# A change to a kernel

A Trainium2 kernel in Tile for eight cores. Each change is traced through the code before it is run; then its result is given, and at the end why.

## The inputs

From the reference program:

~~~python
D_MODEL = 1024
BATCH = 1
SEQ = 512
DEPTH = 1
LRU_WIDTH = D_MODEL
LRU_BLOCKS = 8
LRU_BLOCK_W = LRU_WIDTH // LRU_BLOCKS
LRU_CONV = 4
LRU_C = 8.0
HG_EXPAND = 128
HG_HEADS = D_MODEL // HG_EXPAND
HG_KDIM = HG_HEADS * HG_EXPAND
HG_VHEAD = D_MODEL // HG_HEADS
HG_VDIM = HG_HEADS * HG_VHEAD
HG_CHUNK = 32
D_FF = 2816
FFN_CONV = 3
EPS = 1e-6
IN_SPLITS = (LRU_WIDTH, LRU_WIDTH, HG_KDIM, HG_KDIM, HG_VDIM, HG_VDIM, D_MODEL, D_MODEL)
D_IN = LRU_WIDTH * 2 + HG_KDIM * 2 + HG_VDIM * 2 + D_MODEL * 2
kernel_name = "hybrid_rglru_hgrn2_convffn"
_drawn_inputs = setup_float32
def setup_float32(seed: int = 0) -> dict:
    key = jax.random.key(0)
    ks = jax.random.split(key, 24)
    f32 = jnp.float32
    def nrm(k, shape, fan_in):
        return jax.random.normal(k, shape, f32) * (fan_in ** -0.5)
    def gain(k, shape):
        return 1.0 + 0.02 * jax.random.normal(k, shape, f32)
    def bias(k, shape):
        return 0.02 * jax.random.normal(k, shape, f32)
    u = jax.random.uniform(ks[9], (DEPTH, LRU_WIDTH), f32, 0.9, 0.999)
    s = u ** (1.0 / LRU_C)
    lru_lambda = jnp.log(s) - jnp.log1p(-s)
    return {
        "x": jax.random.normal(ks[0], (BATCH, SEQ, D_MODEL), f32),
        "norm_pre_mix": gain(ks[1], (DEPTH, D_MODEL)),
        "w_in": nrm(ks[2], (DEPTH, D_MODEL, D_IN), D_MODEL),
        "conv_a_w": nrm(ks[3], (DEPTH, LRU_CONV, LRU_WIDTH), LRU_CONV),
        "conv_a_b": bias(ks[4], (DEPTH, LRU_WIDTH)),
        "lru_wa": nrm(ks[5], (DEPTH, LRU_BLOCKS, LRU_BLOCK_W, LRU_BLOCK_W), LRU_BLOCK_W),
        "lru_ba": bias(ks[6], (DEPTH, LRU_WIDTH)),
        "lru_wx": nrm(ks[7], (DEPTH, LRU_BLOCKS, LRU_BLOCK_W, LRU_BLOCK_W), LRU_BLOCK_W),
        "lru_bx": bias(ks[8], (DEPTH, LRU_WIDTH)),
        "lru_lambda": lru_lambda,
        "hg_lb_logits": 0.1 * jax.random.normal(ks[10], (DEPTH + 1, HG_KDIM), f32),
        "hg_norm_g": gain(ks[11], (DEPTH, HG_VDIM)),
        "w_branch_a": nrm(ks[12], (DEPTH, LRU_WIDTH, D_MODEL), LRU_WIDTH),
        "w_branch_b": nrm(ks[13], (DEPTH, HG_VDIM, D_MODEL), HG_VDIM),
        "w_out": nrm(ks[14], (DEPTH, D_MODEL, D_MODEL), D_MODEL),
        "norm_post_mix": gain(ks[15], (DEPTH, D_MODEL)),
        "norm_pre_ffn": gain(ks[16], (DEPTH, D_MODEL)),
        "w_up": nrm(ks[17], (DEPTH, D_MODEL, 2 * D_FF), D_MODEL),
        "conv_f_w": nrm(ks[18], (DEPTH, FFN_CONV, 2 * D_FF), FFN_CONV),
        "conv_f_b": bias(ks[19], (DEPTH, 2 * D_FF)),
        "w_down": nrm(ks[20], (DEPTH, D_FF, D_MODEL), D_FF),
        "norm_post_ffn": gain(ks[21], (DEPTH, D_MODEL)),
    }
def setup_float32(seed=0):
    import zlib
    import numpy as np
    out = dict(_drawn_inputs(seed))
    spreads = {}
    factors = {'lru_ba': 64.0,
     'lru_bx': 44.114,
     'hg_norm_g': 4.029,
     'norm_post_mix': 3.454,
     'norm_pre_ffn': 3.422,
     'conv_f_b': 3.471,
     'norm_post_ffn': 16.291}
    for name, (base, spread) in spreads.items():
        noise = np.random.default_rng([zlib.crc32(name.encode()), seed]).standard_normal(out[name].shape)
        drawn = base * np.exp(spread * noise) if base else spread * noise
        out[name] = __import__('jax').numpy.asarray(drawn.astype(out[name].dtype))
    for name, factor in factors.items():
        out[name] = (out[name] * factor).astype(out[name].dtype)
    return out
def setup_inputs():
    return {k: jnp.asarray(v).astype(jnp.bfloat16) for k, v in setup_float32(0).items()}
~~~

## The kernel

This version passes the check below.

~~~python
import math
from concourse import mybir
import concourse.bass as bass
from concourse.libnrt import PhysicalAddress, get_dma_mask_from_physical, logical_to_physical_core_id
BF = mybir.dt.bfloat16
F32 = mybir.dt.float32
A = mybir.ActivationFunctionType
ALU = mybir.AluOpType
ET = mybir.EngineType
EPS = 1e-6
G8 = [list(range(8))]
FF = 2816
FC = FF // 8
AXES = ("core_a", "core_b", "hbm")
def input_shard_spec():
    return {
        "conv_a_w": (None, None, AXES),
        "conv_a_b": (None, AXES),
        "lru_wa": (None, AXES, None, None),
        "lru_ba": (None, AXES),
        "lru_wx": (None, AXES, None, None),
        "lru_bx": (None, AXES),
        "lru_lambda": (None, AXES),
        "hg_lb_logits": (None, AXES),
        "hg_norm_g": (None, AXES),
        "w_branch_a": (None, None, AXES),
    }
def kernel(tc, ins, outs):
    nc = tc.nc
    out = outs[0]
    with tc.sbuf_pool(name="sb", bufs=1) as sb, tc.psum_pool(name="psA", bufs=3) as pA, tc.psum_pool(
        name="psB", bufs=5
    ) as pB, tc.sbuf_pool(name="rg", bufs=15) as rg, tc.sbuf_pool(name="rb", bufs=12) as rb_:
        pid = nc.sync.partition_id()
        with tc.manual_schedule(engines={ET.PE, ET.Activation, ET.DVE, ET.Pool, ET.SP}):
            _body(nc, tc, ins, out, sb, rg, rb_, pA, pB, pid)
def _body(nc, tc, ins, out, sb, rg, rb_, pA, pB, pid):
    act, dve, pool, pe, sp = nc.scalar, nc.vector, nc.gpsimd, nc.tensor, nc.sync
    def S(name, shape, dt=F32, tag=None):
        if tag is None and dt == F32 and math.prod(shape[1:]) == 512:
            return rg.tile(shape, dt, name=name, tag="ring")
        if tag is None and dt == BF and math.prod(shape[1:]) == 512 and name not in ("ones", "att_sb", "kT0", "kT1"):
            return rb_.tile(shape, dt, name=name, tag="ringb")
        if tag is None:
            return sb.tile(shape, dt, name=name)
        return sb.tile(shape, dt, name=name, tag=tag)
    def PA(name, shape, dt=F32):
        return pA.tile(shape, dt, name=name, tag="A")
    def PB(name, shape, dt=F32):
        return pB.tile(shape, dt, name=name, tag="B")
    x = ins["x"][0]
    xt = S("xt", [128, 4, 1024], BF, tag="xt")
    ones = S("ones", [128, 512], BF)
    dve.memset(ones[:, 0:128], 1.0)
    pr = S("pr", [11, 128], BF)
    dve.memset(pr[:], 0.0)
    prgx = S("prgx", [8, 128], BF)
    act.dma_start(out=prgx[:], in_=ins["norm_pre_mix"][0].rearrange("(k p) -> k p", p=128))
    act.dma_start(out=pr[0:4, :], in_=ins["conv_a_w"][0])
    act.dma_start(out=pr[4:5, :], in_=ins["conv_a_b"][:, :])
    act.dma_start(out=pr[5:6, :], in_=ins["lru_ba"][:, :])
    act.preload_act_table_set("natural_log_exp_and_others")
    xv = x.rearrange("(i p) c -> p i c", p=128)
    for h in range(2):
        sp.dma_start(out=xt[:, :, h * 512 : h * 512 + 512], in_=xv[:, :, h * 512 : h * 512 + 512])
    w_in = ins["w_in"][0]
    wga = S("wga", [128, 8, 8, 128], BF, tag="wgt")
    wg = {g: wga[:, g] for g in range(8)}
    chain = []
    def dep(d, on, why):
        tc.add_manual_dep(
            d.ins, on.ins.name,
            mybir.DependencyInfo(mybir.DependencyClass.Sync, mybir.DependencyReason.DATA), reason=why,
        )
    def paced(dma, depth, gate=None):
        chain.append(dma)
        if depth and len(chain) > depth:
            dep(dma, chain[-1 - depth], "pace")
        if gate is not None:
            dep(dma, gate, "gate")
        return dma
    def load_w(g, h0=0, h1=8):
        paced(sp.dma_start(
            out=wg[g][:, h0:h1],
            in_=w_in[h0 * 128 : h1 * 128, bass.ds(pid * 128 + g * 1024, 128)].rearrange("(k p) c -> p k c", p=128),
        ), 0)
    load_w(0, 0, 4)
    load_w(0, 4, 8)
    load_w(3)
    lwa = S("lwa", [128, 128], BF)
    lwx = S("lwx", [128, 128], BF)
    load_w(2)
    sp.dma_start(out=lwa[:], in_=ins["lru_wa"][0, 0])
    sp.dma_start(out=lwx[:], in_=ins["lru_wx"][0, 0])
    for g in (4, 1, 5, 6, 7):
        load_w(g)
    w_a = S("w_a", [128, 8, 128], BF)
    sp.dma_start(out=w_a[:], in_=ins["w_branch_a"][0].rearrange("(k p) c -> p k c", p=128))
    xm = S("xm", [64, 1024], BF)
    sp.dma_start(out=xm[:], in_=x[bass.ds(pid * 64, 64), :])
    prc = S("prc", [8, FC], BF)
    cfw = ins["conv_f_w"][0].rearrange("t (v c) -> t v c", v=2)
    for t in range(3):
        sp.dma_start(out=prc[t * 2 : t * 2 + 2], in_=cfw[t, :, bass.ds(pid * FC, FC)])
    cfb = ins["conv_f_b"][0].rearrange("(v c) -> v c", v=2)
    sp.dma_start(out=prc[6:8], in_=cfb[:, bass.ds(pid * FC, FC)])
    w_b = S("w_b", [128, 8, 1024], BF, tag="wb")
    w_o = S("w_o", [128, 8, 1024], BF)
    for h in range(8):
        paced(sp.dma_start(out=w_b[:, h], in_=ins["w_branch_b"][0, h * 128 : h * 128 + 128]), 5)
    w_ov = ins["w_out"][0].rearrange("(k p) c -> p k c", p=128)
    def load_wo(h0, h1, gate=None):
        for h in range(h0, h1):
            k, c = slice(h % 4 * 2, h % 4 * 2 + 2), slice(h // 4 * 512, h // 4 * 512 + 512)
            paced(sp.dma_start(out=w_o[:, k, c], in_=w_ov[:, k, c]), 5, gate)
            gate = None
    load_wo(0, 2)
    w_up = S("w_up", [128, 8, 2, FC], BF, tag="wgt")
    def load_up(v, gate=None):
        for h in range(2):
            paced(sp.dma_start(
                out=w_up[:, h * 4 : h * 4 + 4, v],
                in_=ins["w_up"][0, h * 512 : h * 512 + 512, bass.ds(pid * FC + v * FF, FC)].rearrange(
                    "(k p) c -> p k c", p=128
                ),
            ), 4, gate)
            gate = None
    w_d = [S(f"w_d{j}", [128, 8, 1024], BF, tag="wb" if j == 0 else None) for j in range(3)]
    wdv = ins["w_down"][0].rearrange("(r q) c -> q r c", q=FC)
    FT = [(0, 128), (128, 128), (256, 96)]
    def load_wd(js, gate=None, h0=0, h1=4):
        for j in js:
            o, n = FT[j]
            for h in range(h0, h1):
                paced(
                    sp.dma_start(out=w_d[j][0:n, h * 2 : h * 2 + 2], in_=wdv[o : o + n, h * 2 : h * 2 + 2, :]), 3, gate
                )
                gate = None
    ident = S("ident", [128, 128], BF)
    pool.memset(ident[:], 1.0)
    pool.affine_select(
        out=ident[:], in_=ident[:], pattern=[[1, 128]], compare_op=ALU.is_equal, fill=0.0, base=0, channel_multiplier=-1
    )
    for dst, n in (
        (pr[6:7, :], ins["lru_bx"][:, :]), (pr[7:8, :], ins["lru_lambda"][:, :]), (pr[8:10, :], ins["hg_lb_logits"][:, :]),
        (pr[10:11, :], ins["hg_norm_g"][:, :]),
    ):
        pool.dma_start(out=dst, in_=n)
    pr2 = S("pr2", [24, 128], BF)
    for i, n in enumerate(("norm_post_mix", "norm_pre_ffn", "norm_post_ffn")):
        pool.dma_start(out=pr2[i * 8 : i * 8 + 8, :], in_=ins[n][0].rearrange("(k p) -> k p", p=128))
    idf = S("idf", [128, 128])
    dve.memset(ones[:, 128:512], 1.0)
    cst = S("cst", [128, 4])
    dve.memset(cst[:, 0:1], EPS)
    dve.memset(cst[:, 1:2], 1e-18)
    dve.memset(cst[:, 2:3], math.log(0.5))
    eps_b, tiny_b, lnh_b = cst[:, 0:1], cst[:, 1:2], cst[:, 2:3]
    dve.tensor_copy(idf[:], ident[:])
    att_sb = S("att_sb", [128, 512], BF)
    mask = S("mask", [128, 128], BF)
    pool.memset(mask[:], 1.0)
    pool.affine_select(
        out=mask[:], in_=mask[:], pattern=[[1, 128]], compare_op=ALU.is_ge, fill=0.0, base=0, channel_multiplier=-1
    )
    pool.memset(mask[0:64, 64:128], 0.0)
    pool.memset(att_sb[:], 0.0)
    kT = S("kT0", [128, 4, 128], BF)
    vz = [S(f"vz{e}", [128, 4, 128], BF, tag=f"vz{e}") for e in range(2)]
    for e in range(2):
        pool.memset(vz[e][(1 - e) * 64 : (2 - e) * 64], 0.0)
    xaz = S("xaz", [128, 515], BF)
    pool.memset(xaz[:, 0:3], 0.0)
    yaR = [S(f"yaR{h}", [128, 8, 256], BF) for h in range(2)]
    zaR = S("zaR", [128, 8, 64], BF, tag="zaR")
    sbR = S("sbR", [128, 8, 64], BF, tag="sbR")
    ybR = S("ybR", [128, 8, 64], BF, tag="ybR")
    h2R = [S(f"h2R{h}", [128, 8, 128], BF) for h in range(4)]
    yRs = [S(f"yR{j}", [128, 8, 64], BF, tag=f"yR{j}") for j in range(3)]
    finR = [S(f"finR{h}", [64, 8, 512], BF) for h in range(2)]
    warm = PA("warm", [128, 512])
    for i in range(28):
        pe.matmul(warm[:, 0:128], lhsT=ones[:, 0:128], rhs=ones[:, 0:128], start=True, stop=True)
    outs_ = [yaR[0][:], yaR[1][:], zaR[:], sbR[:], ybR[:], *[t[:] for t in h2R], yRs[0][:], yRs[1][:], yRs[2][0:96], finR[0][:], finR[1][:]]
    col = tc.collective(replica_groups=G8, shared_outs=outs_, sems=15)
    cc = col.__enter__()
    cs = cc.sems
    a2a_pat = dict(rearrange="R p S t -> S p R t")
    ag_pat = dict(repeat="R p f -> S p R f")
    def send_a2a(dst, src, sem):
        cc.remote_dma_broadcast_einops(dst, src, remote_sem=cs[sem], **a2a_pat)
        cc.wait_inc(cs[sem], 16, acquire=[dst])
    def send_ag(dst, src, sem):
        cc.remote_dma_broadcast_einops(dst, src, remote_sem=cs[sem], **ag_pat)
        cc.wait_inc(cs[sem], 16, acquire=[dst])
    ss = S("ss", [128, 2, 4])
    sr = S("sr", [128, 4])
    junk = S("junk", [128, 512], BF)
    junk2 = S("junk2", [128, 512], BF)
    rst = S("rst", [128, 4])
    xT = S("xT", [128, 8, 512], BF, tag="xT")
    xTp = [PB(f"xTp{c}", [128, 2, 512], BF) for c in range(4)]
    prm = S("prm", [128, 11])
    gx = S("prg", [128, 8])
    prgp = PA("prgp", [128, 8], BF)
    prp = PA("prp", [128, 11], BF)
    pe.transpose(prgp[:], prgx[:], ident[0:8, 0:8])
    dve.tensor_copy(gx[:], prgp[:])
    def square(h, i, eng):
        sl = xt[:, i, h * 512 : h * 512 + 512]
        if eng is act:
            act.activation(junk[:], sl, A.Square, accum_out=ss[:, h, i : i + 1])
        else:
            eng.scalar_tensor_tensor(
                out=junk2[:], in0=sl, scalar=1.0, in1=sl, op0=ALU.mult, op1=ALU.mult, accum_out=ss[:, h, i : i + 1]
            )
    sp_ = S("sp_", [128, 12])
    for h in range(2):
        for k in range(h * 4, h * 4 + 4):
            for i in range(4):
                pe.transpose(
                    xTp[k // 2][:, k % 2, i * 128 : (i + 1) * 128], xt[:, i, k * 128 : (k + 1) * 128], ident[:]
                )
        if h == 1:
            pe.transpose(prp[:], pr[:], ident[0:11, 0:11])
        for k in range(h * 4, h * 4 + 4):
            if k == 6:
                dve.tensor_copy(prm[:], prp[:])
            dve.tensor_scalar(
                out=xT[:, k], in0=xTp[k // 2][:, k % 2], scalar1=gx[:, k : k + 1], scalar2=None, op0=ALU.mult
            )
        for i in range(4):
            square(h, i, act if (h, i) != (1, 3) else dve)
    dve.tensor_tensor(out=sr[:], in0=ss[:, 0], in1=ss[:, 1], op=ALU.add)
    act.activation(sr[:], sr[:], A.Ln, scale=1.0 / 1024, bias=eps_b)
    act.activation(rst[:], sr[:], A.Exp, scale=-0.5)
    xas = S("xas", [128, 512])
    def proj(name, w, mids=(), src=None):
        p = PA(name, [128, 512])
        mids = dict(mids)
        for k in range(8):
            pe.matmul(p[:], lhsT=w[:, k], rhs=(xT if src is None else src)[:, k], start=k == 0, stop=k == 7)
            if k in mids:
                mids[k]()
        return p
    xa = proj("xa", wg[0])
    act.activation(xas[:], xa[:], A.Copy)
    act.activation(sp_[:, 0:1], prm[:, 7:8], A.Abs)
    act.activation(sp_[:, 1:2], sp_[:, 0:1], A.Exp, scale=-1.0)
    act.activation(sp_[:, 2:3], sp_[:, 1:2], A.Ln, bias=1.0)
    act.preload_act_table_set("exp_and_others")
    cd = S("cd", [128, 4, 128], BF, tag="cd")
    for j in range(4):
        pool.tensor_scalar(out=cd[:, j], in0=ident[:], scalar1=prm[:, j : j + 1], scalar2=1.0, op0=ALU.mult, op1=ALU.mult)
    dve.tensor_scalar(out=sp_[:, 3:4], in0=prm[:, 7:8], scalar1=-1.0, scalar2=0.0, op0=ALU.mult, op1=ALU.max)
    dve.tensor_tensor(out=sp_[:, 6:7], in0=prm[:, 8:9], in1=prm[:, 9:10], op=ALU.subtract)
    dve.tensor_scalar(out=sp_[:, 10:12], in0=prm[:, 5:7], scalar1=0.5, scalar2=None, op0=ALU.mult)
    hgn = S("hgn", [128, 1])
    dve.tensor_scalar(out=hgn[:], in0=prm[:, 10:11], scalar1=0.5, scalar2=None, op0=ALU.mult)
    dve.tensor_tensor(out=sp_[:, 3:4], in0=sp_[:, 3:4], in1=sp_[:, 2:3], op=ALU.add)
    dve.tensor_scalar(out=sp_[:, 4:5], in0=sp_[:, 3:4], scalar1=-4.0, scalar2=None, op0=ALU.mult)
    dve.tensor_scalar(out=sp_[:, 5:6], in0=sp_[:, 3:4], scalar1=4.0, scalar2=None, op0=ALU.mult)
    sc2, nsc2 = sp_[:, 4:5], sp_[:, 5:6]
    act.activation(sp_[:, 6:7], sp_[:, 6:7], A.Tanh, scale=0.5)
    rbp = PB("rbp", [128, 4, 128])
    def rbp_mm():
        for i in range(4):
            pe.matmul(
                rbp[:, i], lhsT=rst[:, i : i + 1].to_broadcast([128, 128]), rhs=idf[:], start=True, stop=True,
                skip_group_check=True,
            )
    fz = proj("fz", wg[3], {4: rbp_mm})
    rbx = S("rbx", [128, 512], tag="rbx")
    rbpf = rbp[:].rearrange("p a b -> p (a b)")
    dve.tensor_tensor(out=xaz[:, 3:515], in0=xas[:], in1=rbpf, op=ALU.mult)
    dve.tensor_copy(rbx[:], rbpf)
    fzz = S("fzz", [128, 512])
    dve.tensor_tensor(out=fzz[:], in0=fz[:], in1=rbx[:], op=ALU.mult)
    rbb = S("rbb", [128, 512], BF, tag="rbb")
    act.activation(rbb[:], rbx[:], A.Copy)
    thf = S("thf", [128, 512])
    dve.tensor_scalar(out=sp_[:, 7:8], in0=sp_[:, 6:7], scalar1=-0.25, scalar2=0.25, op0=ALU.mult, op1=ALU.add)
    dve.tensor_scalar(out=sp_[:, 8:9], in0=sp_[:, 7:8], scalar1=-1.0, scalar2=None, op0=ALU.mult)
    dve.tensor_scalar(out=sp_[:, 9:10], in0=sp_[:, 7:8], scalar1=-1.0, scalar2=1.0, op0=ALU.mult, op1=ALU.add)
    Bc, nBc, Ac = sp_[:, 7:8], sp_[:, 8:9], sp_[:, 9:10]
    xcp = PB("xcp", [128, 512])
    for j in range(4):
        pe.matmul(xcp[:], lhsT=cd[:, j], rhs=xaz[:, j : j + 512], start=j == 0, stop=j == 3)
    rp = PB("rp", [128, 512])
    ip = PB("ip", [128, 512])
    xcb = S("xcb", [128, 512], BF)
    xTn = S("xTn", [128, 8, 512], BF, tag="xt")
    def xn(eng, k):
        eng.tensor_tensor(out=xTn[:, k], in0=xT[:, k], in1=rbb[:], op=ALU.mult)
    xn(dve, 0)
    act.activation(xcb[:], xcp[:], A.Identity, bias=prm[:, 4:5])
    act.activation(thf[:], fzz[:], A.Tanh, scale=0.5)
    def ri_mm():
        pe.matmul(rp[:], lhsT=lwa[:], rhs=xcb[:], start=True, stop=True)
        pe.matmul(ip[:], lhsT=lwx[:], rhs=xcb[:], start=True, stop=True)
    q = proj("q", wg[2], {2: ri_mm})
    thr = S("thr", [128, 512])
    act.activation(thr[:], rp[:], A.Tanh, scale=0.5, bias=sp_[:, 10:11])
    a = S("a", [128, 512])
    act.activation(a[:], thr[:], A.Exp, scale=sc2, bias=sc2)
    thi = S("thi", [128, 512])
    act.activation(thi[:], ip[:], A.Tanh, scale=0.5, bias=sp_[:, 11:12])
    T = S("T", [128, 512])
    act.activation(T[:], thr[:], A.Tanh, scale=nsc2, bias=nsc2)
    act.preload_act_table_set("natural_log_exp_and_others")
    f = S("f", [128, 512])
    dve.tensor_scalar(out=f[:], in0=thf[:], scalar1=Bc, scalar2=Ac, op0=ALU.mult, op1=ALU.add)
    for k in range(1, 5):
        xn(dve, k)
    kk = S("kk", [128, 512])
    a2 = S("a2", [128, 512])
    xn(pool, 5)
    pool.tensor_scalar(out=kk[:], in0=thf[:], scalar1=nBc, scalar2=Bc, op0=ALU.mult, op1=ALU.add)
    xn(pool, 6)
    pool.tensor_tensor(out=a2[:], in0=a[:], in1=a[:], op=ALU.mult)
    xn(pool, 7)
    qz = S("qz", [128, 512])
    dve.tensor_tensor(out=qz[:], in0=q[:], in1=rbx[:], op=ALU.mult)
    uu = S("uu", [128, 512])
    dve.scalar_tensor_tensor(out=uu[:], in0=thi[:], scalar=1.0, in1=xcb[:], op0=ALU.add, op1=ALU.mult)
    dve.scalar_tensor_tensor(out=a2[:], in0=a2[:], scalar=1.0, in1=T[:], op0=ALU.add, op1=ALU.mult)
    lf = S("lf", [128, 512])
    th = [slice(0, 256), slice(256, 512)]
    for c in th:
        act.activation(lf[:, c], f[:, c], A.Ln)
    act.activation(a2[:], a2[:], A.Ln, bias=tiny_b)
    act.activation(a2[:], a2[:], A.Exp, scale=0.5, bias=lnh_b)
    v = PA("v", [128, 4, 128])
    for i in range(4):
        for k in range(8):
            pe.matmul(
                v[:, i], lhsT=xT[:, k, i * 128 : (i + 1) * 128], rhs=wg[4][:, k],
                start=(i == 0 and k == 0), stop=(i == 3 and k == 7), skip_group_check=True,
            )
    vt = S("vt", [128, 4, 128], BF)
    dve.tensor_tensor(out=vt[:], in0=v[:], in1=rst[:].unsqueeze(2).to_broadcast([128, 4, 128]), op=ALU.mult)
    for e in range(2):
        pool.tensor_copy(vz[e][e * 64 : e * 64 + 64], vt[e * 64 : e * 64 + 64])
    pool.tensor_tensor(out=uu[:], in0=uu[:], in1=a2[:], op=ALU.mult)
    Gc = S("Gc", [128, 8, 64])
    Gf = Gc[:].rearrange("p a b -> p (a b)")
    for c in th:
        dve.tensor_tensor_scan(
            out=Gf[:, c], data0=ones[:, c], data1=lf[:, c], initial=0.0 if c.start == 0 else Gf[:, 255:256],
            op0=ALU.mult, op1=ALU.add,
        )
    gd = S("gd", [128, 8, 64])
    for h in range(2):
        n = slice(h * 4, h * 4 + 4)
        dve.tensor_tensor(
            out=gd[:, n], in0=Gc[:, n], in1=Gc[:, n, 31:32].to_broadcast([128, 4, 64]), op=ALU.subtract
        )
    Ad = S("Ad", [128, 7])
    An = S("An", [128, 8])
    dve.memset(An[:, 7:8], 0.0)
    dve.tensor_tensor(out=Ad[:], in0=Gc[:, 1:8, 31], in1=Gc[:, 0:7, 31], op=ALU.subtract)
    Fi = S("Fi", [128, 512])
    Fq = S("Fq", [128, 512])
    gdf = gd[:].rearrange("p a b -> p (a b)")
    for c in th:
        act.activation(Fi[:, c], gdf[:, c], A.Exp, scale=-1.0)
    act.activation(Fq[:], gdf, A.Exp)
    act.activation(An[:, 0:7], Ad[:], A.Exp)
    act.preload_act_table_set("gelu_apprx_tanh_and_others")
    AnE = S("AnE", [128, 64, 8], tag="AnE")
    pool.tensor_copy(AnE[:], An[:].unsqueeze(1).to_broadcast([128, 64, 8]))
    ga = proj("ga", wg[1], src=xTn)
    og = proj("og", wg[5], src=xTn)
    ktb = S("ktb", [128, 512], BF)
    for c in th:
        dve.tensor_tensor(out=ktb[:, c], in0=kk[:, c], in1=Fi[:, c], op=ALU.mult)
    qtb = S("qtb", [128, 512], BF)
    pool.tensor_tensor(out=qtb[:], in0=qz[:], in1=Fq[:], op=ALU.mult)
    kTp = PB("kTp", [128, 4, 128], BF)
    att = PB("att", [128, 4, 128])
    dS = [PB(f"dS{h}", [128, 64, 8]) for h in range(2)]
    hh = S("hh", [128, 512], BF)
    def scan_h(j):
        c = th[j]
        dve.tensor_tensor_scan(
            out=hh[:, c], data0=a[:, c], data1=uu[:, c], initial=0.0 if j == 0 else hh[:, 255:256], op0=ALU.mult,
            op1=ALU.add,
        )
    def kT_mm():
        for i in range(4):
            pe.transpose(kTp[:, i], ktb[:, i * 128 : (i + 1) * 128], ident[:])
        scan_h(0)
        dve.tensor_copy(kT[:], kTp[:])
        scan_h(1)
    def att_mm():
        for i in range(4):
            c = slice(i * 128, (i + 1) * 128)
            pe.matmul(att[:, i], lhsT=ktb[:, c], rhs=qtb[:, c], start=True, stop=True, skip_group_check=True)
    def dS_mm():
        for h in range(2):
            for n in range(8):
                i, e = n // 2, n % 2
                pe.matmul(
                    dS[h][:, :, n], lhsT=kT[:, i], rhs=vz[e][:, i, h * 64 : h * 64 + 64], start=True, stop=True,
                    skip_group_check=True,
                )
    gA = proj("gA", wg[6], {0: kT_mm, 2: dS_mm, 4: att_mm}, src=xTn)
    gel = S("gel", [128, 512], BF)
    act.activation(gel[:], ga[:], A.Gelu_apprx_tanh)
    tho = S("tho", [128, 512])
    act.activation(tho[:], og[:], A.Tanh, scale=0.5)
    U = S("U", [128, 128, 8], BF)
    ya = [S(f"ya{h}", [128, 256], BF) for h in range(2)]
    for h in range(2):
        dve.tensor_tensor_scan(
            out=U[:, h * 64 : h * 64 + 64].rearrange("p e n -> p (e n)"),
            data0=dS[h][:].rearrange("p e n -> p (e n)"),
            data1=AnE[:].rearrange("p e n -> p (e n)"),
            initial=0.0, op0=ALU.add, op1=ALU.mult,
        )
        if h == 0:
            for j in range(2):
                c = slice(j * 256, j * 256 + 256)
                gate = dve.tensor_tensor(out=ya[j][:], in0=hh[:, c], in1=gel[:, c], op=ALU.mult)
                send_ag(yaR[j][:], ya[j][:], 0 if j == 0 else 10)
    attv = att_sb[:].rearrange("p (a b) -> p a b", a=4)
    act.activation(attv, att[:], A.Copy)
    pool.affine_select(
        out=attv, in_=attv, pattern=[[0, 4], [1, 128]], compare_op=ALU.is_ge, fill=0.0, base=0, channel_multiplier=-1
    )
    pool.memset(attv[0:64, :, 64:128], 0.0)
    thA = S("thA", [128, 512])
    act.activation(thA[:], gA[:], A.Tanh, scale=0.5)
    act.preload_act_table_set("natural_log_exp_and_others")
    load_wo(2, 5, gate)
    dve.scalar_tensor_tensor(out=tho[:], in0=tho[:], scalar=1.0, in1=og[:], op0=ALU.add, op1=ALU.mult)
    oT = PB("oT", [128, 512])
    sq = S("sq", [128, 512], BF)
    yn = S("yn", [128, 512])
    ssb = PB("ssb", [128, 512])
    def oT_mm():
        for i in range(4):
            pe.matmul(
                oT[:, i * 128 : (i + 1) * 128], lhsT=vt[:, i], rhs=att_sb[:, i * 128 : (i + 1) * 128],
                start=i == 0, stop=False, skip_group_check=True,
            )
        for n in range(1, 8):
            pe.matmul(
                oT[:, n * 64 : (n + 1) * 64], lhsT=U[:, :, n - 1], rhs=qtb[:, n * 64 : (n + 1) * 64],
                start=False, stop=n == 7, skip_group_check=True,
            )
        for c in th:
            act.activation(sq[:, c], oT[:, c], A.Square)
        dve.scalar_tensor_tensor(out=yn[:], in0=oT[:], scalar=hgn[:], in1=tho[:], op0=ALU.mult, op1=ALU.mult)
    def ssb_mm():
        for c in th:
            pe.matmul(
                ssb[:, c], lhsT=ones[:, 0:128], rhs=sq[:, c], start=c.start == 0, stop=c.start > 0, skip_group_check=True
            )
    xmp = PB("xmp", [128, 8, 64], BF)
    for k in range(8):
        pe.transpose(xmp[:, k], xm[:, k * 128 : (k + 1) * 128], ident[0:64, 0:64])
    pr2p = PB("pr2p", [128, 24], BF)
    pe.transpose(pr2p[:], pr2[:], ident[0:24, 0:24])
    prcp = PB("prcp", [128, 3, 8], BF)
    for j, (o, n) in enumerate(FT):
        pe.transpose(prcp[0:n, j], prc[:, o : o + n], ident[0:8, 0:8])
    gB = proj("gB", wg[7], {2: oT_mm, 5: ssb_mm}, src=xTn)
    zap = PA("zap", [128, 512])
    def zap_mm(h):
        for k in range(8):
            pe.matmul(
                zap[:, h * 256 : h * 256 + 256], lhsT=w_a[:, k], rhs=yaR[h][:, k], start=(h == 0 and k == 0),
                stop=(h == 1 and k == 7), skip_group_check=True,
            )
    zap_mm(0)
    rb = S("rb", [128, 512])
    pmc = S("pmc", [128, 3, 8])
    dve.tensor_copy(pmc[:, 0:2], prcp[:, 0:2])
    dve.tensor_copy(pmc[0:96, 2], prcp[0:96, 2])
    pm2 = S("pm2", [128, 24])
    dve.tensor_copy(pm2[:], pr2p[:])
    for c in th:
        act.activation(rb[:, c], ssb[:, c], A.Ln, scale=1.0 / 128, bias=eps_b)
    yb = S("yb", [128, 512], BF)
    for c in th:
        act.activation(rb[:, c], rb[:, c], A.Exp, scale=-0.5)
        gate = dve.tensor_tensor(out=yb[:, c], in0=yn[:, c], in1=rb[:, c], op=ALU.mult)
    act.preload_act_table_set("exp_and_others")
    thB = S("thB", [128, 512], BF)
    act.activation(thB[:], gB[:], A.Tanh, scale=0.5)
    act.preload_act_table_set("natural_log_exp_and_others")
    send_a2a(ybR[:], yb[:].rearrange("p (s t) -> p s t", s=8), 3)
    load_wo(5, 6, gate)
    send_a2a(sbR[:], thB[:].rearrange("p (s t) -> p s t", s=8), 1)
    def filler(n, name):
        p = PA(name, [128, 512])
        for i in range(n):
            pe.matmul(p[:], lhsT=ones[:, 0:128], rhs=ones[:], start=True, stop=True)
    zap_mm(1)
    g1b = pm2[:, 0:8].unsqueeze(2).to_broadcast([128, 8, 64])
    g2b = pm2[:, 8:16].unsqueeze(2).to_broadcast([128, 8, 64])
    xmb = S("xmb", [128, 8, 64], BF)
    act.activation(xmb[:], xmp[:], A.Copy)
    zaG = S("zaG", [128, 512], BF)
    gate = dve.scalar_tensor_tensor(out=zaG[:], in0=thA[:], scalar=1.0, in1=zap[:], op0=ALU.add, op1=ALU.mult)
    send_a2a(zaR[:], zaG[:].rearrange("p (s t) -> p s t", s=8), 2)
    load_wo(6, 8, gate)
    load_up(0)
    load_up(1)
    load_wd([1], h1=1)
    def mm64(name, w, rhs, order):
        ps = [PB(name + "ab"[c], [128, 4, 64]) for c in range(2)]
        for c, kh in order:
            for k in range(kh * 4, kh * 4 + 4):
                for m in range(4):
                    mm = c * 4 + m
                    pe.matmul(
                        ps[c][:, m], lhsT=w[:, k, mm * 128 : (mm + 1) * 128], rhs=rhs[:, k],
                        start=(k == 0 and m == 0), stop=(k == 7 and m == 3), skip_group_check=True,
                    )
        return ps
    zb = mm64("zb", w_b, ybR, ((0, 0), (0, 1), (1, 0), (1, 1)))
    mx2 = S("mx2", [128, 8, 64])
    mxb = S("mxb", [128, 8, 64], BF)
    hs = [slice(0, 4), slice(4, 8)]
    for c in hs:
        dve.scalar_tensor_tensor(
            out=mx2[:, c], in0=sbR[:, c], scalar=1.0, in1=zb[c.start // 4][:], op0=ALU.add, op1=ALU.mult
        )
        dve.tensor_tensor(out=mxb[:, c], in0=mx2[:, c], in1=zaR[:, c], op=ALU.add)
    o2 = mm64("o2", w_o, mxb, ((0, 0), (1, 0), (0, 1), (1, 1)))
    osq = S("osq", [128, 8, 64], BF)
    og1 = S("og1", [128, 8, 64], BF)
    for c in hs:
        act.activation(osq[:, c], o2[c.start // 4][:], A.Square)
        dve.tensor_tensor(out=og1[:, c], in0=o2[c.start // 4][:], in1=g1b[:, c], op=ALU.mult)
    def colsum(name, src):
        p = PB(name, [128, 64])
        for m in range(8):
            pe.matmul(p[:], lhsT=ones[:, 0:128], rhs=src[:, m], start=m == 0, stop=m == 7)
        return p
    p0 = colsum("p0", osq)
    r1 = S("r1", [128, 64])
    r1b = S("r1b", [128, 64], BF)
    act.activation(r1[:], p0[:], A.Ln, scale=0.25 / 1024, bias=eps_b)
    act.activation(r1b[:], r1[:], A.Exp, scale=-0.5, bias=lnh_b)
    xb = S("xb", [128, 8, 64], BF)
    xsq = S("xsq", [128, 8, 64], BF)
    for c in hs:
        dve.tensor_tensor(out=xb[:, c], in0=og1[:, c], in1=r1b[:].unsqueeze(1).to_broadcast([128, 4, 64]), op=ALU.mult)
    for c in hs:
        dve.tensor_tensor(out=xb[:, c], in0=xb[:, c], in1=xmb[:, c], op=ALU.add)
        if c.start == 0:
            act.activation(xsq[:, c], xb[:, c], A.Square)
        else:
            dve.tensor_tensor(out=xsq[:, c], in0=xb[:, c], in1=xb[:, c], op=ALU.mult)
    filler(4, "fill0")
    p1 = colsum("p1", xsq)
    def tok_stats(name, src):
        p = PB(name, [64, 1])
        for m in range(8):
            pe.matmul(p[:], lhsT=src[:, m], rhs=ones[:, 0:1], start=m == 0, stop=m == 7)
        return p
    p0t = tok_stats("p0t", osq)
    ogT = PB("ogT", [64, 1024], BF)
    for k in range(8):
        pe.transpose(ogT[:, k * 128 : (k + 1) * 128], og1[:, k], ident[:])
    filler(6, "fill1")
    r1t = S("r1t", [64, 1])
    x1 = S("x1", [64, 1024], tag="x1")
    r2 = S("r2", [128, 64])
    r2b = S("r2b", [128, 64], BF)
    act.activation(r2[:], p1[:], A.Ln, scale=1.0 / 1024, bias=eps_b)
    act.activation(r2b[:], r2[:], A.Exp, scale=-0.5)
    act.activation(r1t[:], p0t[:], A.Ln, scale=0.25 / 1024, bias=eps_b[0:64])
    act.activation(r1t[:], r1t[:], A.Exp, scale=-0.5, bias=lnh_b[0:64])
    xg = S("xg", [128, 8, 64], BF)
    for c in hs:
        dve.tensor_tensor(out=xg[:, c], in0=xb[:, c], in1=g2b[:, c], op=ALU.mult)
    act.preload_act_table_set("gelu_apprx_tanh_and_others")
    for h in range(2):
        h2 = S(f"h2{h}", [128, 4, 64], BF)
        gate = dve.tensor_tensor(
            out=h2[:], in0=xg[:, h * 4 : h * 4 + 4], in1=r2b[:].unsqueeze(1).to_broadcast([128, 4, 64]), op=ALU.mult
        )
        for j in range(2):
            send_ag(
                h2R[h * 2 + j][:], h2[:, j * 2 : j * 2 + 2].rearrange("p k t -> p (k t)"), (4, 5, 12, 13)[h * 2 + j]
            )
    load_wd([0], gate)
    load_wd([1], h0=1)
    load_wd([2], h1=3)
    for h in range(2):
        c = slice(h * 512, h * 512 + 512)
        dve.scalar_tensor_tensor(
            out=x1[:, c], in0=ogT[:, c], scalar=r1t[:], in1=xm[:, c], op0=ALU.mult, op1=ALU.add
        )
    hv = [h2R[h][:].rearrange("p r (k t) -> p r k t", k=2) for h in range(4)]
    cv = {}
    def up_mm(p, v_, j, h):
        o, n = FT[j]
        for k in range(2):
            pe.matmul(
                p[0:n], lhsT=w_up[:, h * 2 + k, v_, o : o + n], rhs=hv[h][:, :, k, :],
                start=h == 0 and k == 0, stop=h == 3 and k == 1,
            )
    def conv3(p, v_, j):
        n = FT[j][1]
        c = S(f"c{j}{v_}", [128, 512])
        act.activation(c[0:n], p[0:n], A.Identity, scale=pmc[0:n, j, 4 + v_ : 5 + v_], bias=pmc[0:n, j, 6 + v_ : 7 + v_])
        for t in (1, 0):
            s = 2 - t
            dve.scalar_tensor_tensor(
                out=c[0:n, s:], in0=p[0:n, : 512 - s], scalar=pmc[0:n, j, t * 2 + v_ : t * 2 + v_ + 1], in1=c[0:n, s:],
                op0=ALU.mult, op1=ALU.add,
            )
        cv[v_, j] = c
    def gelu(j):
        c, n = cv[0, j], FT[j][1]
        act.activation(c[0:n], c[0:n], A.Gelu_apprx_tanh)
    for j, (o, n) in enumerate(FT):
        ps = [(PA if (j, v_) in ((0, 0), (0, 1), (1, 0)) else PB)(f"up{j}{v_}", [128, 512]) for v_ in range(2)]
        for v_, h in [(v_, h) for h in range(4) for v_ in range(2)] if j == 0 else [(v_, h) for v_ in range(2) for h in range(4)]:
            up_mm(ps[v_], v_, j, h)
        conv3(ps[0], 0, j)
        conv3(ps[1], 1, j)
        gelu(j)
        y = S(f"y{j}", [128, 8, 64], BF)
        yf = y[:].rearrange("p a b -> p (a b)")
        gate = dve.tensor_tensor(out=yf[0:n], in0=cv[0, j][0:n], in1=cv[1, j][0:n], op=ALU.mult)
        send_a2a(yRs[j][0:n], y[0:n], 6 + j)
    load_wd([2], gate, 3)
    act.preload_act_table_set("natural_log_exp_and_others")
    o3 = [PB(f"o3{h}", [128, 4, 64]) for h in range(2)]
    def down(j, r, c):
        n = FT[j][1]
        for m in range(4):
            mm = c * 4 + m
            pe.matmul(
                o3[c][:, m], lhsT=w_d[j][0:n, r, mm * 128 : (mm + 1) * 128], rhs=yRs[j][0:n, r],
                start=(j == 0 and r == 0 and m == 0), stop=(j == 2 and r == 7 and m == 3), skip_group_check=True,
            )
    for j in range(3):
        for r in range(8 if j < 2 else 6):
            for c in range(2):
                down(j, r, c)
    for c in range(2):
        for r in range(6, 8):
            down(2, r, c)
    g3b = pm2[:, 16:24].unsqueeze(2).to_broadcast([128, 8, 64])
    sq3 = S("sq3", [128, 8, 64], BF)
    og3 = S("og3", [128, 8, 64], BF)
    for c in hs:
        act.activation(sq3[:, c], o3[c.start // 4][:], A.Square)
        dve.tensor_tensor(out=og3[:, c], in0=o3[c.start // 4][:], in1=g3b[:, c], op=ALU.mult)
    o3T = [PB(f"o3T{h}", [64, 512], BF) for h in range(2)]
    def o3_tr(h):
        for k in range(4):
            pe.transpose(o3T[h][:, k * 128 : (k + 1) * 128], og3[:, h * 4 + k], ident[:])
    p3 = tok_stats("p3", sq3)
    o3_tr(0)
    o3_tr(1)
    r3 = S("r3", [64, 1])
    act.activation(r3[:], p3[:], A.Ln, scale=1.0 / 1024, bias=eps_b[0:64])
    act.activation(r3[:], r3[:], A.Exp, scale=-0.5)
    fin = [S(f"fin{h}", [64, 512], BF, tag=f"fin{h}") for h in range(2)]
    for h in range(2):
        c = slice(h * 512, h * 512 + 512)
        dve.scalar_tensor_tensor(
            out=fin[h][:], in0=o3T[h][:], scalar=r3[:], in1=x1[:, c], op0=ALU.mult, op1=ALU.add
        )
    ov = out[0].rearrange("(r p) c -> p r c", p=64)
    for arm in tc.SwitchCoreId([ET.Pool, ET.SP]):
        node = arm.node_id_4
        rank = arm.logical % 8
        first = arm.logical - rank
        phys = [logical_to_physical_core_id(first + i, node, trn_type="TRN2") for i in range(8)]
        pa = PhysicalAddress.from_phys(phys[0])
        masks = [get_dma_mask_from_physical(p, phys[0]) for p in phys]
        engines = [bin(m).count("1") for m in masks]
        for h in range(2):
            cc.remote_dma(
                finR[h][:, rank], fin[h][:], remote_sem=cs[9 if rank < 4 else 11 + 3 * h], pid=pa.pnc, routing_id=pa.rid,
                dma_engine_mask=masks[rank],
            )
        if rank == 0:
            cc.wait_inc(cs[9], 2 * sum(engines[0:4]), acquire=[finR[0][:, 0:4], finR[1][:, 0:4]])
            for h in range(2):
                cc.wait_inc(cs[11 + 3 * h], sum(engines[4:8]), acquire=[finR[h][:, 4:8]])
            for h in range(2):
                sp.dma_start(out=ov[:, 0:4, h * 512 : h * 512 + 512], in_=finR[h][:, 0:4])
            for h in range(2):
                sp.dma_start(out=ov[:, 4:8, h * 512 : h * 512 + 512], in_=finR[h][:, 4:8])
    col.__exit__(None, None, None)
~~~

## The check

Each version is built for the chip and then run in the instruction-level simulator with its race detector on. The run must end, and the outputs must be finite and agree with the reference within bounds. A version can fail by a data race, a semaphore race, a deadlock, NaN or inf, wrong values, a read of memory that it has not written, or a refusal by the build. The simulator fills memory that was never written with NaN and refuses most reads of bytes that still belong to an earlier tile. Tile gives a tile its slot at its first write; tiles of one tag take their slots in the order in which the code first writes them, while other ready work may be reordered; a deadlock over slots is found when the kernel is built.

## Change 1, to the kernel above

~~~diff
--- before.py
+++ after.py
@@ -96,8 +96,9 @@
         load_w(g)
     w_a = S("w_a", [128, 8, 128], BF)
     sp.dma_start(out=w_a[:], in_=ins["w_branch_a"][0].rearrange("(k p) c -> p k c", p=128))
-    xm = S("xm", [64, 1024], BF)
-    sp.dma_start(out=xm[:], in_=x[bass.ds(pid * 64, 64), :])
+    xm = S("xm", [128, 512], BF, tag="xm")
+    for h in range(2):
+        sp.dma_start(out=xm[h * 64 : h * 64 + 64], in_=x[bass.ds(pid * 64, 64), h * 512 : h * 512 + 512])
     prc = S("prc", [8, FC], BF)
     cfw = ins["conv_f_w"][0].rearrange("t (v c) -> t v c", v=2)
     for t in range(3):
@@ -177,12 +178,12 @@
     ybR = S("ybR", [128, 8, 64], BF, tag="ybR")
     h2R = [S(f"h2R{h}", [128, 8, 128], BF) for h in range(4)]
     yRs = [S(f"yR{j}", [128, 8, 64], BF, tag=f"yR{j}") for j in range(3)]
-    finR = [S(f"finR{h}", [64, 8, 512], BF) for h in range(2)]
+    finR = [S(f"finR{h}", [128, 8, 256], BF) for h in range(2)]
     warm = PA("warm", [128, 512])
     for i in range(28):
         pe.matmul(warm[:, 0:128], lhsT=ones[:, 0:128], rhs=ones[:, 0:128], start=True, stop=True)
     outs_ = [yaR[0][:], yaR[1][:], zaR[:], sbR[:], ybR[:], *[t[:] for t in h2R], yRs[0][:], yRs[1][:], yRs[2][0:96], finR[0][:], finR[1][:]]
-    col = tc.collective(replica_groups=G8, shared_outs=outs_, sems=15)
+    col = tc.collective(replica_groups=G8, shared_outs=outs_, sems=16)
     cc = col.__enter__()
     cs = cc.sems
     a2a_pat = dict(rearrange="R p S t -> S p R t")
@@ -457,9 +458,9 @@
             pe.matmul(
                 ssb[:, c], lhsT=ones[:, 0:128], rhs=sq[:, c], start=c.start == 0, stop=c.start > 0, skip_group_check=True
             )
-    xmp = PB("xmp", [128, 8, 64], BF)
-    for k in range(8):
-        pe.transpose(xmp[:, k], xm[:, k * 128 : (k + 1) * 128], ident[0:64, 0:64])
+    xmp = PB("xmp", [128, 4, 128], BF)
+    for k in range(4):
+        pe.transpose(xmp[:, k], xm[:, k * 128 : (k + 1) * 128], ident[:])
     pr2p = PB("pr2p", [128, 24], BF)
     pe.transpose(pr2p[:], pr2[:], ident[0:24, 0:24])
     prcp = PB("prcp", [128, 3, 8], BF)
@@ -501,7 +502,9 @@
     g1b = pm2[:, 0:8].unsqueeze(2).to_broadcast([128, 8, 64])
     g2b = pm2[:, 8:16].unsqueeze(2).to_broadcast([128, 8, 64])
     xmb = S("xmb", [128, 8, 64], BF)
-    act.activation(xmb[:], xmp[:], A.Copy)
+    act.activation(
+        xmb[:].rearrange("p (h k) t -> p h k t", h=2), xmp[:].rearrange("p k (h t) -> p h k t", h=2), A.Copy
+    )
     zaG = S("zaG", [128, 512], BF)
     gate = dve.scalar_tensor_tensor(out=zaG[:], in0=thA[:], scalar=1.0, in1=zap[:], op0=ALU.add, op1=ALU.mult)
     send_a2a(zaR[:], zaG[:].rearrange("p (s t) -> p s t", s=8), 2)
@@ -558,23 +561,27 @@
     filler(4, "fill0")
     p1 = colsum("p1", xsq)
     def tok_stats(name, src):
-        p = PB(name, [64, 1])
+        p = PB(name, [128, 1])
         for m in range(8):
-            pe.matmul(p[:], lhsT=src[:, m], rhs=ones[:, 0:1], start=m == 0, stop=m == 7)
+            pe.matmul(
+                p[:], lhsT=src[:, m].unsqueeze(1).to_broadcast([128, 2, 64]), rhs=ones[:, 0:1], start=m == 0, stop=m == 7
+            )
         return p
     p0t = tok_stats("p0t", osq)
-    ogT = PB("ogT", [64, 1024], BF)
-    for k in range(8):
-        pe.transpose(ogT[:, k * 128 : (k + 1) * 128], og1[:, k], ident[:])
+    def both(t):
+        return t[:].rearrange("p (h k) t -> p k h t", h=2)
+    ogT = PB("ogT", [128, 512], BF)
+    for k in range(4):
+        pe.transpose(ogT[:, k * 128 : (k + 1) * 128], both(og1)[:, k], ident[:])
     filler(6, "fill1")
-    r1t = S("r1t", [64, 1])
-    x1 = S("x1", [64, 1024], tag="x1")
+    r1t = S("r1t", [128, 1])
+    x1 = S("x1", [128, 512], tag="x1")
     r2 = S("r2", [128, 64])
     r2b = S("r2b", [128, 64], BF)
     act.activation(r2[:], p1[:], A.Ln, scale=1.0 / 1024, bias=eps_b)
     act.activation(r2b[:], r2[:], A.Exp, scale=-0.5)
-    act.activation(r1t[:], p0t[:], A.Ln, scale=0.25 / 1024, bias=eps_b[0:64])
-    act.activation(r1t[:], r1t[:], A.Exp, scale=-0.5, bias=lnh_b[0:64])
+    act.activation(r1t[:], p0t[:], A.Ln, scale=0.25 / 1024, bias=eps_b)
+    act.activation(r1t[:], r1t[:], A.Exp, scale=-0.5, bias=lnh_b)
     xg = S("xg", [128, 8, 64], BF)
     for c in hs:
         dve.tensor_tensor(out=xg[:, c], in0=xb[:, c], in1=g2b[:, c], op=ALU.mult)
@@ -591,11 +598,7 @@
     load_wd([0], gate)
     load_wd([1], h0=1)
     load_wd([2], h1=3)
-    for h in range(2):
-        c = slice(h * 512, h * 512 + 512)
-        dve.scalar_tensor_tensor(
-            out=x1[:, c], in0=ogT[:, c], scalar=r1t[:], in1=xm[:, c], op0=ALU.mult, op1=ALU.add
-        )
+    dve.scalar_tensor_tensor(out=x1[:], in0=ogT[:], scalar=r1t[:], in1=xm[:], op0=ALU.mult, op1=ALU.add)
     hv = [h2R[h][:].rearrange("p r (k t) -> p r k t", k=2) for h in range(4)]
     cv = {}
     def up_mm(p, v_, j, h):
@@ -654,24 +657,21 @@
     for c in hs:
         act.activation(sq3[:, c], o3[c.start // 4][:], A.Square)
         dve.tensor_tensor(out=og3[:, c], in0=o3[c.start // 4][:], in1=g3b[:, c], op=ALU.mult)
-    o3T = [PB(f"o3T{h}", [64, 512], BF) for h in range(2)]
-    def o3_tr(h):
-        for k in range(4):
-            pe.transpose(o3T[h][:, k * 128 : (k + 1) * 128], og3[:, h * 4 + k], ident[:])
+    o3T = PB("o3T", [128, 512], BF)
     p3 = tok_stats("p3", sq3)
-    o3_tr(0)
-    o3_tr(1)
-    r3 = S("r3", [64, 1])
-    act.activation(r3[:], p3[:], A.Ln, scale=1.0 / 1024, bias=eps_b[0:64])
+    for k in range(4):
+        pe.transpose(o3T[:, k * 128 : (k + 1) * 128], both(og3)[:, k], ident[:])
+    r3 = S("r3", [128, 1])
+    act.activation(r3[:], p3[:], A.Ln, scale=1.0 / 1024, bias=eps_b)
     act.activation(r3[:], r3[:], A.Exp, scale=-0.5)
-    fin = [S(f"fin{h}", [64, 512], BF, tag=f"fin{h}") for h in range(2)]
+    fin = [S(f"fin{h}", [128, 256], BF, tag=f"fin{h}") for h in range(2)]
     for h in range(2):
-        c = slice(h * 512, h * 512 + 512)
+        c = slice(h * 256, h * 256 + 256)
         dve.scalar_tensor_tensor(
-            out=fin[h][:], in0=o3T[h][:], scalar=r3[:], in1=x1[:, c], op0=ALU.mult, op1=ALU.add
+            out=fin[h][:], in0=o3T[:, c], scalar=r3[:], in1=x1[:, c], op0=ALU.mult, op1=ALU.add
         )
     ov = out[0].rearrange("(r p) c -> p r c", p=64)
-    for arm in tc.SwitchCoreId([ET.Pool, ET.SP]):
+    for arm in tc.SwitchCoreId([ET.Pool, ET.SP, ET.Activation]):
         node = arm.node_id_4
         rank = arm.logical % 8
         first = arm.logical - rank
@@ -679,17 +679,20 @@
         pa = PhysicalAddress.from_phys(phys[0])
         masks = [get_dma_mask_from_physical(p, phys[0]) for p in phys]
         engines = [bin(m).count("1") for m in masks]
+        sem = ((9, 15), (11, 14))
         for h in range(2):
             cc.remote_dma(
-                finR[h][:, rank], fin[h][:], remote_sem=cs[9 if rank < 4 else 11 + 3 * h], pid=pa.pnc, routing_id=pa.rid,
+                finR[h][:, rank], fin[h][:], remote_sem=cs[sem[rank // 4][h]], pid=pa.pnc, routing_id=pa.rid,
                 dma_engine_mask=masks[rank],
             )
         if rank == 0:
-            cc.wait_inc(cs[9], 2 * sum(engines[0:4]), acquire=[finR[0][:, 0:4], finR[1][:, 0:4]])
             for h in range(2):
-                cc.wait_inc(cs[11 + 3 * h], sum(engines[4:8]), acquire=[finR[h][:, 4:8]])
-            for h in range(2):
-                sp.dma_start(out=ov[:, 0:4, h * 512 : h * 512 + 512], in_=finR[h][:, 0:4])
-            for h in range(2):
-                sp.dma_start(out=ov[:, 4:8, h * 512 : h * 512 + 512], in_=finR[h][:, 4:8])
+                for g in range(2):
+                    r = slice(g * 4, g * 4 + 4)
+                    cc.wait_inc(cs[sem[g][h]], sum(engines[r]), acquire=[finR[h][:, r]])
+                    for e, u in ((sp, 0), (act, 1)):
+                        e.dma_start(
+                            out=ov[:, r, u * 512 + h * 256 : u * 512 + h * 256 + 256],
+                            in_=finR[h][u * 64 : u * 64 + 64, r],
+                        )
     col.__exit__(None, None, None)
~~~

### Trace

**Step 1. Hunks in order.**
- `xm` goes from `[64, 1024]` to `[128, 512]` BF with tag "xm", loaded by two SP DMAs.
- `finR[h]` goes from `[64, 8, 512]` to `[128, 8, 256]`; `sems` goes from 15 to 16.
- `xmp` becomes `[128, 4, 128]`, with four full transposes.
- `xmb`'s copy takes rearranged views.
- `tok_stats` gives `[128, 1]` with a repeated `lhsT`; `ogT` becomes `[128, 512]` through `both`; `r1t` and `x1` get 128 partitions.
- `x1` is made in one instruction instead of two.
- One `o3T` tile replaces two; `r3` and `fin` are reshaped.
- The last switch adds Activation. The four (rank group, h) pairs each get a semaphore, and the output DMAs alternate between SP and Activation.

**Step 2. Load of `xm` and its pool.** `S` sends an untagged BF tile with 512 elements per partition, four names apart, to `rb_`. Would `xm` enter that ring and hold a slot until `x1`? `tag="xm"` makes `tag is None` false, so it lands in `sb` under a tag nothing else uses. DMA h=0 fills partitions 0–63 with channels 0–511, and h=1 fills 64–127 with channels 512–1023. All 128 rows are written before a read. Hence `xm[h*64+t, j] = x[t, h*512+j]`.

**Step 3. `xmp` and `xmb`.** For k=0, `xm[:, 0:128]` is [128, 128] and `ident[:]` is 128 by 128, matching the 128 input partitions. The result is `xmp[p, k, h*64+t] = x[t, h*512+k*128+p]`. The tile takes 4·128·2 = 1024 bytes, within one 2 KiB bank.

The copy reads "p k (h t) -> p h k t" and writes "p (h k) t -> p h k t"; both are [128, 2, 4, 64]. For h=1, k=3 the output index is 7 and the channel is 512+384+p = 7·128+p. That is the old meaning of `xmb[:, 7]`. ScalarE reads PSUM in bf16 legally and writes SBUF.

**Step 4. `tok_stats`.** `src[:, m]` is [128, 64]; `unsqueeze(1).to_broadcast([128, 2, 64])` is a 128-column stationary operand whose outer step is 0. Is a repeated stationary operand legal? `rbp_mm` already uses a step-0 `lhsT`, and partitions still come from dim 0 alone, as the Trainium skill's SBUF page requires; later dims are element steps. Whether the builder compares shapes by product or by axis for a 3-D `lhsT` is not printed.

The output has 128 partitions and 1 column. Partitions t and 64+t both receive token t's sum. m=0 starts and m=7 stops; the first matmul covers all four quadrants, so no later one adds to stale data.

**Step 5. `ogT` and `x1`.** `both(og1)` has shape [128, 4, 2, 64]; index k gives [128, 2, 64] with step 256 over h. For k=0 the columns are blocks 0 and 4; for k=3, blocks 3 and 7. The transpose puts (h, t) on partition h·64+t, so `ogT[h*64+t, k*128+p]` is channel h·512+k·128+p of token t. This agrees with `xm`'s layout. The in-operand has 128 elements per partition against `out` [128, 128], the same 3-D question as in step 4.

`x1[:]` then takes `ogT` from PSUM, `r1t` [128, 1] and `xm` from SBUF: one PSUM tensor input, all starting at partition 0. `eps_b` and `lnh_b` are now the full 128 rows of `cst`, which the memsets fill over all partitions. The one instruction covers all 512 columns.

**Step 6. PSUM slots at the tail.** psB has five slots. `o3T` is named before `p3`, but a slot is given at the first write: `p3` by its matmul, then `o3T` by its transposes. The live tiles are `o30`, `o31`, `p3`, `o3T`: four, where the earlier version had five. Could `o3T` wait on something behind it? It needs `og3`, which DVE makes from `o30` and `o31` without `o3T`. No cycle forms. `ogT` keeps one slot and is smaller.

**Step 7. `fin`.** `fin[h]` takes columns h·256 to h·256+255 of `o3T` and `x1`. For partition u·64+t, column j it holds channel u·512+h·256+j. `o3T[:, c]` starts at byte 0 or 512, aligned. `fin` has 256 elements per partition and its own tag, so no ring. `finR` falls from 8192 to 4096 bytes per partition each, `xm` from 2048 to 1024, `x1` from 4096 to 2048: space shrinks.

**Step 8. Remote sends and semaphores.** `sem = ((9, 15), (11, 14))`. Rank 0 sends h=0 on 9 and h=1 on 15; rank 3 likewise; rank 4 to rank 7 use 11 and 14. Index 15 is legal with `sems=16`. Is any of them already used? The other indices are 0, 10, 3, 1, 2, 4, 5, 12, 13, 6, 7, 8. None repeats.

Each semaphore gets one DMA from each of four ranks. The wait is `sum(engines[r])` with r a slice 0:4 or 4:8. The old factor 2 on `cs[9]` counted two DMAs per rank; it goes because h=1 moved to 15. All increments must arrive for each wait to pass, so a partial sum from one sender cannot stand in for another. Per-DMA increments follow the mask, unchanged.

**Step 9. Readers of `finR`.** The removed waits covered ranks 0–3 for both h at once and ranks 4–7 by h. The new loop has (h=0,g=0), (0,1), (1,0), (1,1), each acquiring `finR[h][:, r]` over all 128 partitions. Both DMAs, u=0 on rows 0–63 and u=1 on rows 64–127, read only that slice after it.

Does the Activation queue see a wait possibly executed elsewhere? `acquire=` makes the slice a tracked write, so its Activation reader gets an edge; Activation is in both the switch list and `manual_schedule`. The sends precede the waits in every arm, so no rank waits before sending.

**Step 10. Output addresses.** `ov[:, r, u*512+h*256 : +256]` is [64, 4, 256], as is `finR[h][u*64:u*64+64, r]`. The (u, h) starts are 0, 256, 512, 768: all 1024 columns once, and g covers all eight ranks. The SP and Activation writes are disjoint in DRAM.

**Step 11. Weighing.** Layouts agree from load to store, counts match and space falls. The riskiest new access is the Activation queue's read of `finR[h][64:128, r]`, closed by `cc.wait_inc(cs[sem[g][h]], sum(engines[r]), acquire=[finR[h][:, r]])`. The remaining doubt is the builder's view of 3-D stationary and transpose operands, which no printed line refuses. The forecast is a pass.

Verdict before the run: it passes the check (chance of passing: 84 in 100).

### Result

The version was refused by the build.

~~~text
AssertionError: matmul: the stationary operand (lhsT) lowers to [[512, 128], [0, 2], [1, 64]], which must be a [K, M] pattern with exactly one free dimension (got 3 dims including the partition dim); slice or rearrange lhsT so its free dims merge (the compiler back end: "RHS AP can only have one free dimension")
~~~

## Trying a fix

Steps 4 and 5 left open whether a stationary operand may have two free dimensions; the message refuses it. `osq[:, m]` with the inserted repeat lowers to [[512, 128], [0, 2], [1, 64]]: 8·64 = 512 elements per row, 128 partitions, then a step-0 pair over 64 tokens. Steps 0 and 1 cannot merge. The changed `tok_stats` line set it off; `rbp_mm` has one step-0 free dimension. `sq3` repeats the slip. The two transposes of `both(og1)` and `both(og3)` likely share it: `out = in.T @ identity` makes the input stationary, with free dimensions 2 at step 256 and 64 at step 1. A repair must store 128 adjacent columns before TensorE reads them: squares written twice, and `og1`, `og3` ordered as k, then half and token. This keeps the 128-partition results that the change wanted.

~~~diff
--- before.py
+++ after.py
@@ -534,13 +534,16 @@
         dve.tensor_tensor(out=mxb[:, c], in0=mx2[:, c], in1=zaR[:, c], op=ALU.add)
     o2 = mm64("o2", w_o, mxb, ((0, 0), (1, 0), (0, 1), (1, 1)))
-    osq = S("osq", [128, 8, 64], BF)
-    og1 = S("og1", [128, 8, 64], BF)
+    osq = S("osq", [128, 8, 128], BF)
+    og1 = S("og1", [128, 4, 128], BF)
+    def half(t, c):
+        return t[:, :, c.start * 16 : c.start * 16 + 64]
     for c in hs:
-        act.activation(osq[:, c], o2[c.start // 4][:], A.Square)
-        dve.tensor_tensor(out=og1[:, c], in0=o2[c.start // 4][:], in1=g1b[:, c], op=ALU.mult)
+        for u in range(2):
+            act.activation(osq[:, c, u * 64 : u * 64 + 64], o2[c.start // 4][:], A.Square)
+        dve.tensor_tensor(out=half(og1, c), in0=o2[c.start // 4][:], in1=g1b[:, c], op=ALU.mult)
     def colsum(name, src):
         p = PB(name, [128, 64])
         for m in range(8):
-            pe.matmul(p[:], lhsT=ones[:, 0:128], rhs=src[:, m], start=m == 0, stop=m == 7)
+            pe.matmul(p[:], lhsT=ones[:, 0:128], rhs=src[:, m, 0:64], start=m == 0, stop=m == 7)
         return p
     p0 = colsum("p0", osq)
@@ -552,5 +555,5 @@
     xsq = S("xsq", [128, 8, 64], BF)
     for c in hs:
-        dve.tensor_tensor(out=xb[:, c], in0=og1[:, c], in1=r1b[:].unsqueeze(1).to_broadcast([128, 4, 64]), op=ALU.mult)
+        dve.tensor_tensor(out=xb[:, c], in0=half(og1, c), in1=r1b[:].unsqueeze(1).to_broadcast([128, 4, 64]), op=ALU.mult)
     for c in hs:
         dve.tensor_tensor(out=xb[:, c], in0=xb[:, c], in1=xmb[:, c], op=ALU.add)
@@ -565,13 +568,11 @@
         for m in range(8):
             pe.matmul(
-                p[:], lhsT=src[:, m].unsqueeze(1).to_broadcast([128, 2, 64]), rhs=ones[:, 0:1], start=m == 0, stop=m == 7
+                p[:], lhsT=src[:, m], rhs=ones[:, 0:1], start=m == 0, stop=m == 7
             )
         return p
     p0t = tok_stats("p0t", osq)
-    def both(t):
-        return t[:].rearrange("p (h k) t -> p k h t", h=2)
     ogT = PB("ogT", [128, 512], BF)
     for k in range(4):
-        pe.transpose(ogT[:, k * 128 : (k + 1) * 128], both(og1)[:, k], ident[:])
+        pe.transpose(ogT[:, k * 128 : (k + 1) * 128], og1[:, k], ident[:])
     filler(6, "fill1")
     r1t = S("r1t", [128, 1])
@@ -653,13 +654,14 @@
             down(2, r, c)
     g3b = pm2[:, 16:24].unsqueeze(2).to_broadcast([128, 8, 64])
-    sq3 = S("sq3", [128, 8, 64], BF)
-    og3 = S("og3", [128, 8, 64], BF)
+    sq3 = S("sq3", [128, 8, 128], BF)
+    og3 = S("og3", [128, 4, 128], BF)
     for c in hs:
-        act.activation(sq3[:, c], o3[c.start // 4][:], A.Square)
-        dve.tensor_tensor(out=og3[:, c], in0=o3[c.start // 4][:], in1=g3b[:, c], op=ALU.mult)
+        for u in range(2):
+            act.activation(sq3[:, c, u * 64 : u * 64 + 64], o3[c.start // 4][:], A.Square)
+        dve.tensor_tensor(out=half(og3, c), in0=o3[c.start // 4][:], in1=g3b[:, c], op=ALU.mult)
     o3T = PB("o3T", [128, 512], BF)
     p3 = tok_stats("p3", sq3)
     for k in range(4):
-        pe.transpose(o3T[:, k * 128 : (k + 1) * 128], both(og3)[:, k], ident[:])
+        pe.transpose(o3T[:, k * 128 : (k + 1) * 128], og3[:, k], ident[:])
     r3 = S("r3", [128, 1])
     act.activation(r3[:], p3[:], A.Ln, scale=1.0 / 1024, bias=eps_b)
~~~

Every changed stationary operand is now one run of 128 columns, in the same (half, token) order as `xm`. `osq` and `sq3` hold 1024 elements, so they leave the ring and add 4096 bytes per partition to `sb`, below the 11264 that change 1 frees; the ring only gets easier. `colsum` reads the first copy. What remains is a fault behind the first one, in the final sends or the Activation output DMAs. A pass is likely. Chance of passing: 86 in 100.

The patched version passed the check.

The run confirms that the build accepts the new operands and that the check passes; the patched version was not run on a chip. The patch cures the fault for the check. It costs four added Squares and 4096 bytes per partition. The try said that a repair "must store 128 adjacent columns". That is stricter than the rule: the one free dimension need not have step 1, as `U[:, :, n - 1]` with its step of 8 shows. No run tested the transpose hunks alone, so that they share the fault is inferred from `out = in.T @ identity`. The try's "11264 that change 1 frees" omits `fin`: two tiles save 512 each, making 12288.

## Why change 1 failed

The deciding rule is that, outside DoubleRow, a matmul's stationary operand must reduce to exactly one free dimension beside the partition dimension. It comes from the message, in which the builder quotes the compiler back end. Before the change, `src[:, m]` with 64 adjacent tokens and `og1[:, k]` and `og3[:, h * 4 + k]` with 64 adjacent columns kept every such operand within the rule.

On a chip. The build refuses this version, so no program exists and nothing reaches a chip.

The trace in hindsight. Step 4 met the deciding line and passed it. It asked whether a repeated stationary operand is legal and answered with `rbp_mm`, whose likeness in step size hid the difference in dimension count. Stationary operands of the passing kernel such as `src[:, m]`, `cd[:, j]` and `U[:, :, n - 1]` reduce to one free step; writing the new one as steps and counts would have shown that it does not.

Step 5 formed the view `both(og1)` with step 256 over h and left it as "the same 3-D question". Step 11 then treated the absence of a printed refusal as grounds for a pass.

The layouts in steps 3 and 5 stand, since the patched version keeps the same order of half and token on the partitions.

To carry over. When a change gives a matmul a broadcast or rearranged `lhsT`, write the operand as step and count pairs and merge them: outside DoubleRow the builder accepts exactly one free dimension, and a passing step-0 operand with one free dimension says nothing about one with two.
